# A change to a kernel

A Trainium2 kernel in raw Bass. Each change is traced through the code before it is run; then its result is given, and at the end why.

## The inputs

From the reference program:

~~~python
D_MODEL = 1024
BATCH = 1
SEQ = 256
DEPTH = 2
MEM_LEN = 256
ATTN_HEADS = 8
ATTN_WIDTH = D_MODEL // 2
ATTN_HEAD_DIM = ATTN_WIDTH // ATTN_HEADS
POOL_GROUPS = 4
POOL_WIDTH = D_MODEL // 4
POOL_GROUP_DIM = POOL_WIDTH // POOL_GROUPS
POOL_WINDOWS = (2, 4, 8, 16)
CONV_GROUPS = 4
CONV_WIDTH = D_MODEL // 4
CONV_K = 3
MIX_WIDTH = ATTN_WIDTH + POOL_WIDTH + CONV_WIDTH
IN_SPLIT_WIDTHS = (ATTN_WIDTH, ATTN_WIDTH, ATTN_WIDTH, POOL_WIDTH, CONV_WIDTH, CONV_WIDTH, CONV_WIDTH)
IN_PROJ_WIDTH = sum(IN_SPLIT_WIDTHS)
DILATED_BRANCHES = ((128, 1), (512, 4), (2048, 16))
MAX_WINDOW = 2048
Q_BLOCK = 128
NEG_INF = -1e30
REL_BUCKETS = 32
REL_MAX_DIST = 128
XATTN_HEADS = 4
XATTN_HEAD_DIM = 128
XATTN_WIDTH = XATTN_HEADS * XATTN_HEAD_DIM
D_FF_DENSE = 2816
N_EXPERTS = 8
TOP_K = 2
D_FF_EXPERT = 3584
N_DENSE = (DEPTH + 1) // 2
N_MOE = DEPTH // 2
EPS = 1e-6
kernel_name = "hybrid_dilated_pool_conv_moe_trunk"
_drawn_inputs = setup_inputs
def setup_inputs(seed: int = 0) -> dict:
    key = jax.random.key(seed)
    ks = jax.random.split(key, 24)
    f32 = jnp.float32
    def w(k, shape, fan_in):
        return jax.random.normal(k, shape, f32) * (fan_in ** -0.5)
    def gain(k, shape):
        return 1.0 + 0.02 * jax.random.normal(k, shape, f32)
    return {
        "x": jax.random.normal(ks[0], (BATCH, SEQ, D_MODEL), f32),
        "mem": jax.random.normal(ks[1], (BATCH, MEM_LEN, D_MODEL), f32),
        "rel_bias": 0.5 * jax.random.normal(ks[2], (REL_BUCKETS, ATTN_HEADS), f32),
        "mem_norm_g": gain(ks[3], (D_MODEL,)),
        "mix_norm_g": gain(ks[4], (DEPTH, D_MODEL)),
        "w_in": w(ks[5], (DEPTH, D_MODEL, IN_PROJ_WIDTH), D_MODEL),
        "conv_w": w(ks[6], (DEPTH, CONV_K, CONV_WIDTH), CONV_K),
        "pool_w": w(ks[7], (DEPTH, POOL_GROUPS, POOL_GROUP_DIM, POOL_GROUP_DIM), POOL_GROUP_DIM),
        "pool_scale": gain(ks[8], (DEPTH, POOL_WIDTH)) + 0.1 * jax.random.normal(ks[9], (DEPTH, POOL_WIDTH), f32),
        "w_out": w(ks[10], (DEPTH, MIX_WIDTH, D_MODEL), MIX_WIDTH),
        "xattn_norm_g": gain(ks[11], (DEPTH, D_MODEL)),
        "wq_x": w(ks[12], (DEPTH, D_MODEL, XATTN_WIDTH), D_MODEL),
        "wkv_x": w(ks[13], (DEPTH, D_MODEL, 2 * XATTN_WIDTH), D_MODEL),
        "wo_x": w(ks[14], (DEPTH, XATTN_WIDTH, D_MODEL), XATTN_WIDTH),
        "ffn_norm_g": gain(ks[15], (DEPTH, D_MODEL)),
        "w13_dense": w(ks[16], (N_DENSE, D_MODEL, 2 * D_FF_DENSE), D_MODEL),
        "w2_dense": w(ks[17], (N_DENSE, D_FF_DENSE, D_MODEL), D_FF_DENSE),
        "router_w": w(ks[18], (N_MOE, D_MODEL, N_EXPERTS), D_MODEL),
        "w13_moe": w(ks[19], (N_MOE, N_EXPERTS, D_MODEL, 2 * D_FF_EXPERT), D_MODEL),
        "w2_moe": w(ks[20], (N_MOE, N_EXPERTS, D_FF_EXPERT, D_MODEL), D_FF_EXPERT),
        "final_norm_g": gain(ks[21], (D_MODEL,)),
    }
def setup_inputs(seed=0):
    import zlib
    import numpy as np
    out = dict(_drawn_inputs(seed))
    spreads = {}
    factors = {'mem_norm_g': 4.799, 'xattn_norm_g': 8.0, 'final_norm_g': 7.555, 'ffn_norm_g': 3.043}
    for name, (base, spread) in spreads.items():
        noise = np.random.default_rng([zlib.crc32(name.encode()), seed]).standard_normal(out[name].shape)
        drawn = base * np.exp(spread * noise) if base else spread * noise
        out[name] = __import__('jax').numpy.asarray(drawn.astype(out[name].dtype))
    for name, factor in factors.items():
        out[name] = (out[name] * factor).astype(out[name].dtype)
    return out
~~~

## The kernel

This version passes the check below. Parts that the changes do not touch are left out, as marked.

~~~python
from contextlib import ExitStack
import numpy as np
import concourse.bass as bass
from concourse import mybir
F32, F32R, I32, BF16 = mybir.dt.float32, mybir.dt.float32r, mybir.dt.int32, mybir.dt.bfloat16
ACT = mybir.ActivationFunctionType
ALU = mybir.AluOpType
AX = mybir.AxisListType
P = 128
D = 1024
KD = D // P
T = 256
NT = T // P
DEPTH = 2
EPS = 1e-6
HEADS, DH = 8, 64
PAIRS = HEADS // 2
WINDOWS = ((128, 1), (512, 4), (2048, 16))
BUCKETS, MAX_DIST = 32, 128
MASKED = -1e30
XHEADS, XDH = 4, 128
XSCALE = XDH ** -0.5
IN_W = 2560
FD = 2816
FE = 3584
NE = 8
OVER = 3
ITEMS = NE + OVER
FT = 512
UNIT = 2048
RAW = 6
SPLIT = 3
LAYER_UNITS = 22
DENSE_UNITS = 33
ITEM_UNITS = 6 * (FE // FT)
DENSE_STEPS = FD // FT
DENSE_TURNS = DENSE_STEPS + 1
ITEM_STEPS = FE // FT
MOE_BASE = DEPTH * LAYER_UNITS + DENSE_UNITS
SKEW_W, SKEW_P = 384, 32
def _bucket(dist):
    exact = BUCKETS // 2
    d = np.maximum(dist, 1).astype(np.float32)
    large = exact + (np.log(d / exact) / np.log(MAX_DIST / exact) * (BUCKETS - exact)).astype(np.int32)
    large = np.minimum(large, BUCKETS - 1)
    return np.where(dist < exact, dist, large).astype(np.int32)
def shape_constants():
# ... lines 48 to 64 left out
    less8 = np.tile(np.arange(NE, dtype=np.float32) - NE, (P, NT, 1))
    return {"bias_table": table, "pool_inv": inv, "mats": mats, "less8": less8}
def unit(w, k0, kn, c0, cn):
    rows = w[k0 * P:(k0 + kn) * P, c0:c0 + cn]
    return rows.reshape(kn, P, cn).transpose(1, 0, 2).reshape(P, kn * cn)
def layer_units(w_in, w_out, wkv, wq, wo):
    q, k, v = (list(range(512 * i, 512 * (i + 1))) for i in range(3))
    u, b, c, h = (list(range(1536 + 256 * i, 1792 + 256 * i)) for i in range(4))
    w_in = w_in[:, v + q + k + u + c + h + b]
    out = [unit(w_in, 4 * m, 4, c * 512, 512) for c in range(IN_W // 512) for m in range(2)]
    out += [unit(w_out, k, 4, c * 512, 512) for c, k in ((0, 4), (1, 4), (0, 0), (1, 0))]
    out += [unit(wkv, 4 * m, 4, 0, 512) for m in range(2)]
    out += [unit(wq, 4 * m, 4, 0, 512) for m in range(2)]
    out += [unit(wkv, 4 * m, 4, 512, 512) for m in range(2)]
    return np.stack(out + [unit(wo, 0, 4, c * 512, 512) for c in range(2)])
def up_blocks(w13, col, width):
    return [unit(w13, 4 * m, 4, col, width) for m in range(2)]
def down_blocks(w2, j):
    return [unit(w2, 4 * j + 2 * m, 2, 0, D) for m in range(2)]
def swiglu_units(w13, w2, ff):
    steps = ff // FT
    out = up_blocks(w13, ff, FT) + up_blocks(w13, 0, FT)
    for j in range(1, steps):
        out += up_blocks(w13, ff + j * FT, FT) + up_blocks(w13, j * FT, FT) + down_blocks(w2, j - 1)
    return np.stack(out + down_blocks(w2, steps - 1))
def dense_units(w13, w2):
    c, f = DENSE_STEPS * FT, FT // 2
    full = swiglu_units(w13, w2, FD)
    part = [unit(w13, 0, KD, FD + c, f), unit(w13, 0, KD, c, f)]
    return np.stack([*full[:-2], *part, *full[-2:], unit(w2, 4 * DENSE_STEPS, 2, 0, D)])
def weight_blocks(given):
    blocks = {"layer_units": np.stack([layer_units(given["w_in"][l], given["w_out"][l], given["wkv_x"][l],
                                                   given["wq_x"][l], given["wo_x"][l]) for l in range(DEPTH)])}
    blocks["dense_units"] = dense_units(given["w13_dense"][0], given["w2_dense"][0])
    w13, w2 = given["w13_moe"][0], given["w2_moe"][0]
    blocks["moe_units"] = np.concatenate([swiglu_units(w13[e], w2[e], FE) for e in range(NE)])
    return blocks
class Chain:
    def __init__(self, eng, sem):
        self.eng, self.sem, self.n = eng, sem, 0
    def step(self, ins):
        ins.then_inc(self.sem, 1)
        self.n += 1
        return ins
    def wait(self):
        self.eng.wait_ge(self.sem, self.n)
    def link(self, ins):
        self.step(ins)
        self.wait()
class Stream:
    def __init__(self, first, rounds, off):
        self.halves, self.rounds, self.off = first * 2, rounds, off
    def upto(self, u, half=1):
        return self.halves + (2 * u + half + 1)
    def landed(self, u):
        return (self.rounds + ((self.off + u) // RAW + 1)) * 16
    def slot(self, u):
        return (self.off + u) % RAW
    def split(self, u):
        return (self.off + u) % SPLIT
def units_from(first):
    return Stream(first, first // RAW, first % RAW)
def layer_stream(l):
    return units_from(l * (LAYER_UNITS + DENSE_UNITS))
def item_stream(i, u=0, rounds=0):
    return Stream(i * ITEM_UNITS + (u + MOE_BASE), i * (ITEM_UNITS // RAW) + (rounds + MOE_BASE // RAW), MOE_BASE % RAW)
def build(nc, io):
    with ExitStack() as ctx:
        _build(nc, io, ctx)
def _build(nc, io, ctx):
    def sb(name, shape, dt=F32):
        return ctx.enter_context(nc.sbuf_tensor(name, shape, dt))
    sems = {}
    def sem(name):
        if name not in sems:
            sems[name] = ctx.enter_context(nc.semaphore(name))
        return sems[name]
# ... lines 142 to 184 left out
    top = sb("top", [P, 8, NT])
# ... lines 186 to 188 left out
    first = sb("first", [P, OVER + 2])
# ... lines 190 to 194 left out
    S = prob[:, 0, 0:NT * P].rearrange("p (t r) -> p t r", t=NT)
    bank = [ctx.enter_context(nc.psum_tensor(f"bank{i}", [P, 512], F32)) for i in range(8)]
    skew = nc.dram_tensor("skew", [HEADS, SKEW_P, SKEW_W], F32, kind="Internal")
    sent = nc.dram_tensor("sent", [(ITEMS + 1) * P, D], F32, kind="Internal").ap()
    done = nc.dram_tensor("done", [ITEMS * P, D], F32, kind="Internal").ap()
    above = pool_a[:, 0, 0:NT * NE * NE].rearrange("p (t a b) -> p t a b", t=NT, a=NE)
    level = pool_a[:, 1, 0:NT * NE * NE].rearrange("p (t a b) -> p t a b", t=NT, a=NE)
    earlier = pool_b[:, 0, 0:NE * NE].rearrange("p (a b) -> p a b", a=NE)
# ... lines 203 to 211 left out
    mean, half_mean, lnv, r0, newton, rstd = (norm_s[:, i, :] for i in range(6))
    ident = mats[:, 0, :]
    before = counts[:, 0, :]
# ... lines 215 to 235 left out
    last_sT = xT_hi[:, 4, :]
# ... lines 237 to 239 left out
    def banks4(b):
        return bank[b][:, :].rearrange("p (k t) -> p k t", t=P)
    block = ctx.enter_context(nc.Block())
    def used(eng, st, u):
        eng.wait_ge(sem("unit_used"), st.upto(u) + 2 * SPLIT)
    def hold(eng, name, count):
        eng.wait_ge(sem(name), count)
        eng.sem_inc(sem("held"), 1)
    @block.sync
    def _(sp):
        def load(st, u, src, width=UNIT):
            hold(sp, "raw_free", st.upto(u))
            sp.dma_start(raw[:, st.slot(u), 0:width], src).then_inc(sem(f"raw{st.slot(u)}"), 16)
# ... lines 253 to 293 left out
        for t in range(NT):
            for half in range(2):
                s = slice(half * 512, (half + 1) * 512)
                sp.wait_ge(sem("xn_ready"), 4 * (3 * DEPTH + 1) + 2 * t + half + 1)
                sp.dma_start(io["out"][0, t * P:(t + 1) * P, s], xn[:, t, s]).then_inc(sem("out_done"), 16)
        sp.wait_ge(sem("out_done"), 32 * NT)
    @block.gpsimd
    def _(pool):
        def load_gain(m, row):
            pool.wait_ge(sem("xn_ready"), m * 4)
            pool.dma_start(g_row[:, :], row.rearrange("(o d) -> o d", o=1).broadcast_to([P, D]))\
                .then_inc(sem("gain_in"), 16)
# ... lines 306 to 339 left out
        def place(c, t):
            return bass.IndirectOffsetOnAxis(ap=row_i[:, c, t:t + 1], axis=0)
        def fetch(i):
            pool.dma_start(xg, sent[i * P:(i + 1) * P, :]).then_inc(sem("xg_in"), 16)
        def send_back(i):
            pool.wait_ge(sem("rows_sb"), 2 * (i + 2))
            pool.dma_start(done[i * P:(i + 1) * P, :], y_sb).then_inc(sem("rows_out"), 16)
            pool.wait_ge(sem("rows_out"), 16 * (i + 1))
            pool.sem_inc(sem("y_free"), 1)
# ... lines 349 to 389 left out
    def _(act):
        def hi(st, u, which=(0, 1), free=None):
            act.wait_ge(sem(f"raw{st.slot(u)}"), st.landed(u))
            n = UNIT // 2
            for half in which:
                act.wait_ge(sem("unit_used"), st.upto(*free) + 2 * SPLIT if free else st.upto(u, half))
                act.activation(w_hi[:, st.split(u), half, :], raw[:, st.slot(u), half * n:(half + 1) * n], ACT.Copy)\
                    .then_inc(sem("unit_hi"), 1)
        def hi_whole(st, u):
            act.wait_ge(sem(f"raw{st.slot(u)}"), st.landed(u))
            act.wait_ge(sem("unit_used"), st.upto(u))
            act.activation(w_hi[:, st.split(u), :, :].rearrange("p a n -> p (a n)"), raw[:, st.slot(u), :], ACT.Copy)\
                .then_inc(sem("unit_hi"), 2)
        def square(m, t, half, src, scratch=None):
            s = slice(half * 512, (half + 1) * 512)
            out = xn[:, t, s] if scratch is None else scratch[:, half, :]
            act.activation(out, src[t][:, s], ACT.Square, accum_out=ss[:, t, half:half + 1])\
                .then_inc(sem("square"), 1)
        def squares_of_sum(m, n, t, half, scratch=None):
            act.wait_ge(sem("x_part"), 4 * n + 2 * t + half + 1)
            square(m, t, half, x_tiles, scratch)
        def guess(m, t):
            act.wait_ge(sem("square"), 4 * m + 2 * t + 2)
            act.wait_ge(sem("half_mean"), NT * m + t + 1)
            act.activation(lnv[:, t:t + 1], ss[:, t, 1:2], ACT.Ln, scale=1.0 / D, bias=half_mean[:, t:t + 1])\
                .then_inc(sem("ln_act"), 1)
            act.wait_ge(sem("ln_act"), NT * m + t + 1)
            act.activation(r0[:, t:t + 1], lnv[:, t:t + 1], ACT.Exp, scale=-0.5).then_inc(sem("rstd_guess"), 1)
        def turned_hi(m, t, banks, dst):
            for half in range(2):
                act.wait_ge(sem("xT_mm"), m * 4 + 2 * t + half + 1)
                act.activation(dst[:, 4 * half:4 * half + 4, t * P:(t + 1) * P], banks4(banks[half]), ACT.Copy)\
                    .then_inc(sem("xT_hi"), 1)
        def norm_of_sum(m, n, banks, st, u):
            squares_of_sum(m, n, 0, 0)
            squares_of_sum(m, n, 0, 1)
            guess(m, 0)
            hi(st, u, which=(0,))
            squares_of_sum(m, n, 1, 0)
            turned_hi(m, 0, banks[0:2], xT_hi)
            hi(st, u, which=(1,))
            squares_of_sum(m, n, 1, 1)
            guess(m, 1)
            hi(st, u + 1)
            turned_hi(m, 1, banks[2:4], xT_hi)
        def silu_tiles(width, tiles, g_bank):
            for t in range(tiles):
                act.activation(hid[:, t, 0:width], bank[g_bank + t][:, 0:width], ACT.Silu)\
                    .then_inc(sem("silu"), 1)
        def hidT_hi(width, tiles, g_bank):
            for t in range(tiles):
                n = width // P
                act.activation(yT_hi[:, 0:n, t * P:(t + 1) * P], banks4(g_bank + t)[:, 0:n, :], ACT.Copy)\
                    .then_inc(sem("hidT_hi"), 1)
# ... lines 444 to 455 left out
        for l in range(DEPTH):
# ... lines 457 to 474 left out
            for b in range(2):
                act.activation(qk[:, 0, 2 * b:2 * b + 2, :], bank[4 + b][:, :].rearrange("p (c t) -> p c t", c=2),
                               ACT.Copy, scale=DH ** -0.5).then_inc(sem("q_sb"), 1)
            hi(st, 6)
            hi(st, 7)
            for h in range(HEADS):
                act.wait_ge(sem("logits"), l * HEADS + h + 1)
                for t, (a, b) in enumerate(((0, P), (P, 3 * P))):
                    act.activation(prob[:, h % 2, a:b], prob[:, h % 2, a:b], ACT.Exp, bias=nmx[:, h % 2, t:t + 1],
                                   accum_out=den[:, t, h:h + 1]).then_inc(sem("exp"), 1)
                if h == 2:
# ... lines 486 to 494 left out
            for b in range(2):
                act.activation(yT_hi[:, 4 + b, :], bank[6][:, b * T:(b + 1) * T], ACT.Copy, scale=pool_s[:, b:b + 1])\
                    .then_inc(sem("pool_hi"), 1)
            hi(st, 12)
# ... lines 499 to 517 left out
            hi(st, 20)
            if l == DEPTH - 1:
                act.wait_ge(sem("mats_in"), 16)
                act.activation(counts[:, :, :], mats[:, 1:3, :], ACT.Copy).then_inc(sem("counts"), 1)
                act.wait_ge(sem("router_in"), 32)
                act.activation(router_parts[:, :, 0:NE], router[:, :, :], ACT.Copy).then_inc(sem("router_hi"), 1)
            for h in range(XHEADS):
# ... lines 525 to 527 left out
                for t in range(NT):
                    act.activation(prob[:, h % 2, t * T:(t + 1) * T], bank[2 + h % 2][:, t * T:(t + 1) * T], ACT.Exp,
                                   scale=XSCALE, bias=nmx[:, h % 2, t:t + 1],
                                   accum_out=den[:, t, h:h + 1]).then_inc(sem("xexp"), 1)
                if h == 0:
# ... lines 533 to 538 left out
            for t in range(NT):
                act.wait_ge(sem("xyT_mm"), l * 2 + t + 1)
                act.activation(yT_hi[:, 0:4, t * P:(t + 1) * P], banks4(4 + t), ACT.Copy).then_inc(sem("xyT_hi"), 1)
            if l == DEPTH - 1:
                m, n = 3 * l + 3, 3 * l + 1
                squares_of_sum(m, n, 0, 0, spare)
# ... lines 545 to 552 left out
                for t in range(NT):
                    act.wait_ge(sem("rms"), t + 1)
                    act.activation(xn[:, t, :], xn[:, t, :], ACT.Copy, scale=rstd[:, t:t + 1]).then_inc(sem("rows_normed"), 1)
                hi(st, 23, which=(1,))
            else:
                norm_of_sum(3 * l + 3, 3 * l + 1, (4, 5, 6, 7), st, 23)
            if l < 1:
                st = units_from(LAYER_UNITS)
                hi(st, 3)
                act.preload_act_table(ACT.Silu)
                hi(st, 4)
                hi(st, 5)
# ... lines 565 to 576 left out
                        hi(st, e + 7)
                e = 6 * DENSE_STEPS - 2
                act.wait_ge(sem("hidT_mm"), DENSE_STEPS)
                hidT_hi(FT, NT, 2)
                hi(st, e + 1)
                hi(st, e + 2)
                used(act, st, e + 1)
                silu_tiles(FT // 2, NT, 2)
                act.preload_act_table_set("natural_log_exp_and_others")
                hi(st, e + 3)
                act.wait_ge(sem("hidT_mm"), DENSE_STEPS + 1)
                hidT_hi(FT // 2, NT, 2)
                hi(st, e + 4)
                hi(st, e + 5)
                norm_of_sum(4, 2, (0, 1, 2, 3), st, e + 6)
        act.wait_ge(sem("top_diff"), 1)
        for t in range(NT):
            act.activation(top[:, 2, t:t + 1], top[:, 1, t:t + 1], ACT.Exp, scale=rstd[:, t:t + 1]).then_inc(sem("top_exp"), 1)
        hi(layer_stream(DEPTH - 1), 24)
        act.preload_act_table(ACT.Silu)
        def gathered_hi(i):
            for b in range(2):
                act.wait_ge(sem("gather_mm"), i * 2 + b + 1)
                act.activation(xgT_hi[:, 4 * b:4 * b + 4, :], banks4(6 + b), ACT.Copy).then_inc(sem("gather_hi"), 1)
        def rows_out(i):
            act.wait_ge(sem("unit_used"), i * (2 * ITEM_UNITS) + 2 * (MOE_BASE + SPLIT))
            act.wait_ge(sem("y_free"), i)
            for col in range(2):
                act.activation(y_sb[:, col * 512:(col + 1) * 512], bank[4 + col][:, :], ACT.Copy)\
                    .then_inc(sem("rows_sb"), 1)
        def item(i, first=False):
            st = item_stream(i)
            def turned_hidden(j):
                act.wait_ge(sem("hidT_mm"), i * ITEM_STEPS + (j + 1) + DENSE_TURNS)
                act.activation(hT_hi[j % 2], banks4(3), ACT.Copy).then_inc(sem("hidT_hi"), 1)
            if not first:
                hi_whole(st, 0)
                hi_whole(st, 1)
                rows_out(i)
                hi_whole(st, 2)
            for u in range(3, 6):
                hi_whole(st, u)
            used(act, st, 3)
            silu_tiles(FT, 1, 2)
            hi_whole(st, 6)
            for j in range(1, ITEM_STEPS):
                e = 6 * j - 2
                turned_hidden(j - 1)
                for u in range(e + 3, e + 6):
                    hi_whole(st, u)
                used(act, st, e + 3)
                silu_tiles(FT, 1, 2)
                hi_whole(st, e + 6)
                if j < ITEM_STEPS - 1:
                    hi_whole(st, e + 7)
                    hi_whole(st, e + 8)
            turned_hidden(ITEM_STEPS - 1)
            hi_whole(st, ITEM_UNITS - 1)
            gathered_hi(i + 1)
        act.sem_inc(sem("rows_sb"), 2)
        gathered_hi(0)
        item(0, first=True)
        with act.Fori(1, NE) as i:
            item(i)
        act.wait_ge(sem("info_ready"), 1)
        n_items = act.value_load(info[0:1, 0:1], min_val=NE, max_val=ITEMS)
        with act.If(n_items > NE):
            item(NE)
            with act.If(n_items > NE + 1):
                item(NE + 1)
                with act.If(n_items > NE + 2):
                    item(NE + 2)
                act.nop()
            act.nop()
        act.nop()
        act.preload_act_table_set("natural_log_exp_and_others")
        act.wait_ge(sem("unit_used"), n_items * (2 * ITEM_UNITS) + 2 * (MOE_BASE + SPLIT))
        for col in range(2):
            act.activation(last_hi[:, col * 512:(col + 1) * 512], bank[4 + col][:, :], ACT.Copy).then_inc(sem("last_hi"), 1)
        for t in range(NT):
            for half in range(2):
                squares_of_sum(3 * DEPTH + 1, 3 * DEPTH - 1, t, half)
            guess(3 * DEPTH + 1, t)
    @block.vector
    def _(dve):
        c = Chain(dve, sem("dve_step"))
        def lo(st, u, which=(0, 1)):
            n = UNIT // 2
            for half in which:
                dve.wait_ge(sem("unit_hi"), st.upto(u, half))
                dve.tensor_tensor(w_lo[:, st.split(u), half, :], raw[:, st.slot(u), half * n:(half + 1) * n],
                                  w_hi[:, st.split(u), half, :].bitcast(F32), ALU.subtract)\
                    .then_inc(sem("raw_free"), 1)
        def lo_whole(st, u):
            dve.wait_ge(sem("unit_hi"), st.upto(u))
            dve.tensor_tensor(w_lo[:, st.split(u), :, :].rearrange("p a n -> p (a n)"), raw[:, st.slot(u), :],
                              w_hi[:, st.split(u), :, :].rearrange("p a n -> p (a n)").bitcast(F32), ALU.subtract)\
                .then_inc(sem("raw_free"), 2)
        def rest(out, src, hi_part):
            return dve.tensor_tensor(out, src, hi_part.bitcast(F32), ALU.subtract)
        def half_means(m, t):
            dve.wait_ge(sem("square"), 4 * m + 2 * t + 1)
            dve.tensor_scalar(half_mean[:, t:t + 1], ss[:, t, 0:1], 1.0 / D, EPS, ALU.mult, ALU.add)\
                .then_inc(sem("half_mean"), 1)
        def root(m, t, told=False):
# ... lines 682 to 688 left out
            c.link(dve.tensor_scalar(newton[:, a], newton[:, a], -0.5, 1.5, ALU.mult, ALU.add))
            last = dve.tensor_tensor(rstd[:, a], r0[:, a], newton[:, a], ALU.mult)
            if told:
                last.then_inc(sem("rms"), 1)
            else:
                c.link(last)
        def scaled(m, t, src):
            dve.wait_ge(sem("gain_in" if m else "first_gain_in"), 16 * m if m else 16)
            for half in range(2):
                s = slice(half * 512, (half + 1) * 512)
                dve.scalar_tensor_tensor(xn[:, t, s], src[t][:, s], rstd[:, t:t + 1], g_row[:, s],
                                         ALU.mult, ALU.mult).then_inc(sem("xn_ready"), 1)
        def turned_lo(m, t, banks, dst_hi, dst_lo):
            for half in range(2):
                dve.wait_ge(sem("xT_hi"), m * 4 + 2 * t + half + 1)
                s = (slice(None), slice(4 * half, 4 * half + 4), slice(t * P, (t + 1) * P))
                rest(dst_lo[s], banks4(banks[half]), dst_hi[s]).then_inc(sem("xT_lo"), 1)
        def add_part(t, half, b):
            s = slice(half * 512, (half + 1) * 512)
            dve.tensor_tensor(x[:, t, s], x[:, t, s], bank[b][:, :], ALU.add).then_inc(sem("x_part"), 1)
        def norm_of_sum(m, before, sums, banks, last, u, st):
            dve.wait_ge(sem("sum_mm"), before + 1)
            add_part(0, 0, sums[0])
            half_means(m, 0)
            dve.wait_ge(sem("sum_mm"), before + 2)
            add_part(0, 1, sums[2])
            root(m, 0)
            scaled(m, 0, x_tiles)
            if last[0] is None:
                dve.wait_ge(sem("sum_mm"), before + 3)
            else:
                used(dve, st, last[0])
            add_part(1, 0, sums[1])
            half_means(m, 1)
            turned_lo(m, 0, banks[0:2], xT_hi, xT_lo)
            used(dve, st, last[1])
            add_part(1, 1, sums[3])
            lo(st, u)
            root(m, 1)
            scaled(m, 1, x_tiles)
            turned_lo(m, 1, banks[2:4], xT_hi, xT_lo)
            lo(st, u + 1)
        def gate_tiles(width, tiles, silus, u_bank=0):
            for t in range(tiles):
                dve.wait_ge(sem("silu"), silus + (t + 1))
                dve.tensor_tensor(hid[:, t, 0:width], hid[:, t, 0:width], bank[u_bank + t][:, 0:width], ALU.mult)\
                    .then_inc(sem("hid_ready"), 1)
        def hidT_lo(width, tiles, g_bank, his):
            n = width // P
            for t in range(tiles):
                dve.wait_ge(sem("hidT_hi"), his + (t + 1))
                s = (slice(None), slice(0, n), slice(t * P, (t + 1) * P))
                rest(yT_lo[s], banks4(g_bank + t)[:, 0:n, :], yT_hi[s]).then_inc(sem("hidT_lo"), 1)
# ... lines 742 to 748 left out
        for t in range(NT):
            half_means(0, t)
            root(0, t)
            scaled(0, t, x_tiles)
        st = layer_stream(0)
        turned_lo(0, 0, (0, 1), xT_hi, xT_lo)
        lo(st, 0)
# ... lines 756 to 760 left out
        for l in range(DEPTH):
# ... lines 762 to 780 left out
            A, B = pool_a[:, :, 16:], pool_b[:, :, 16:]
            U = pool_u[:, :, 2:]
            def back(buf, k):
                return buf[:, :, 16 - k:16 - k + T]
# ... lines 785 to 905 left out
            lo(st, 22)
            if l == DEPTH - 1:
                m = 3 * l + 3
                def times_gain(t, half):
                    s = slice(half * 512, (half + 1) * 512)
                    dve.tensor_tensor(xn[:, t, s], x[:, t, s], g_row[:, s], ALU.mult).then_inc(sem("xn_ready"), 1)
# ... lines 912 to 960 left out
        def over_experts(ap):
            return ap.unsqueeze(2).broadcast_to([P, NT, NE])
# ... lines 963 to 976 left out
        c.link(dve.scalar_tensor_tensor(tmp8[:, :, :], rank, 1.0, mask[:, :, :], ALU.add, ALU.mult))
        dve.wait_ge(sem("mats_in"), 16)
        for t in range(NT):
            last = dve.tensor_scalar(S[:, t, :], iota, 1.0, tmp8[:, t, 0:1], ALU.add, ALU.is_equal)
        last.then_inc(sem("select"), 1)
        for t in range(NT):
            last = dve.tensor_scalar(last_S[:, t, :], iota, 1.0, tmp8[:, t, NE - 1:NE], ALU.add, ALU.is_equal)
        last.then_inc(sem("last_S"), 1)
        c.step(dve.tensor_scalar(last_in, tmp8[:, :, NE - 1], float(P), None, ALU.is_le))
        c.step(dve.tensor_scalar(sel1[:, :, :], place8, 0.0, None, ALU.is_equal))
        c.step(dve.tensor_scalar(sel2[:, :, :], place8, 1.0, None, ALU.is_equal))
        c.wait()
        c.link(dve.tensor_tensor(place8, sel2[:, :, :], sel1[:, :, :], ALU.subtract))
        c.link(dve.tensor_tensor(place8, place8, lg[:, :, :], ALU.mult))
        dve.tensor_reduce(top[:, 1, :], place8, AX.X, ALU.add).then_inc(sem("top_diff"), 1)
        lo(layer_stream(DEPTH - 1), 23)
        def gathered_lo(i):
            for b in range(2):
                dve.wait_ge(sem("gather_hi"), i * 2 + b + 1)
                rest(xgT_lo[:, 4 * b:4 * b + 4, :], banks4(6 + b), xgT_hi[:, 4 * b:4 * b + 4, :])\
                    .then_inc(sem("gather_lo"), 1)
        dve.wait_ge(sem("rank_mm"), 2)
        c.step(dve.tensor_scalar(over[:, :], bank[3][:, 0:NE], float(P), None, ALU.is_gt))
        c.step(dve.tensor_scalar(base[:, :], less8[:, 0, :], float(P), float(NE * P), ALU.mult, ALU.add))
        dve.wait_ge(sem("last_S"), 1)
        c.wait()
        c.step(dve.tensor_scalar(tmp8[:, :, :], tmp8[:, :, :], -1.0, None, ALU.add))
        c.step(dve.tensor_reduce(first[:, OVER + 1:OVER + 2], over[:, :], AX.X, ALU.add))
        c.step(dve.tensor_scalar(pick[:, 0, :], less8[:, 0, :], float(-NE), None, ALU.is_gt))
        c.wait()
        c.step(dve.tensor_tensor(over_earlier, earlier, over[:, :].unsqueeze(1).broadcast_to([P, NE, NE]), ALU.mult))
        c.step(dve.tensor_scalar(past, tmp8[:, :, :], float(P), None, ALU.is_ge))
        c.wait()
        c.step(dve.tensor_reduce(turn_of, over_earlier, AX.X, ALU.add))
        c.step(dve.tensor_scalar(pick[:, 0, :], pick[:, 0, :], first[:, OVER + 1:OVER + 2], float(P), ALU.mult, ALU.mult))
        c.step(dve.tensor_scalar(first[:, 0:1], first[:, OVER + 1:OVER + 2], float(NE), None, ALU.add))
        c.wait()
        gathered_lo(0)
        c.step(dve.tensor_scalar(second, turn_of, float(P), None, ALU.mult))
        c.step(dve.tensor_tensor(base[:, :], base[:, :], pick[:, 0, :], ALU.add))
        c.wait()
        c.step(dve.tensor_tensor(tmp8[:, :, :], tmp8[:, :, :], base[:, :].unsqueeze(1).broadcast_to([P, NT, NE]), ALU.add))
        c.step(dve.tensor_tensor(pick[:, :, :], turn_of.unsqueeze(1).broadcast_to([P, OVER, NE]), number, ALU.is_equal))
        c.step(dve.tensor_tensor(second, second, base[:, :], ALU.subtract))
        c.wait()
        c.step(dve.tensor_tensor(pick[:, :, :], pick[:, :, :], over[:, :].unsqueeze(1).broadcast_to([P, OVER, NE]), ALU.mult))
        c.wait()
        c.step(dve.tensor_tensor(past, past, second.unsqueeze(1).broadcast_to([P, NT, NE]), ALU.mult))
        c.step(dve.tensor_tensor(pick[:, :, :], pick[:, :, :], less8[:, 0, :].unsqueeze(1).broadcast_to([P, OVER, NE]),
                                 ALU.mult))
        c.wait()
        c.step(dve.tensor_tensor(tmp8[:, :, :], tmp8[:, :, :], past, ALU.add))
        c.step(dve.tensor_reduce(first[:, 1:OVER + 1], pick[:, :, :], AX.X, ALU.min))
        c.wait()
        c.step(dve.tensor_tensor(row8[:, 0, :, :], sel1[:, :, :], tmp8[:, :, :], ALU.mult))
        c.step(dve.tensor_tensor(row8[:, 1, :, :], sel2[:, :, :], tmp8[:, :, :], ALU.mult))
        c.step(dve.tensor_scalar(first[:, 1:OVER + 1], first[:, 1:OVER + 1], float(NE), float(NE - 1), ALU.add, ALU.min))
        c.wait()
        c.step(dve.tensor_reduce(row[:, :, :], row8, AX.X, ALU.add))
        dve.tensor_copy(info[0:1, :], first[0:1, :]).then_inc(sem("info_ready"), 1)
        c.wait()
        dve.tensor_copy(row_i[:, :, :], row[:, :, :]).then_inc(sem("rows_known"), 1)
        lo(layer_stream(DEPTH - 1), 24)
        def gates():
            dve.wait_ge(sem("top_exp"), NT)
            c.link(dve.tensor_scalar(top[:, 6, :], top[:, 2, :], 1.0, None, ALU.add))
            c.link(dve.reciprocal(top[:, 7, :], top[:, 6, :]))
            c.link(dve.tensor_tensor(top[:, 6, :], top[:, 2, :], top[:, 7, :], ALU.mult))
        def last_rows():
            dve.wait_ge(sem("last_sT_mm"), 1)
            dve.tensor_copy(last_sT, bank[5][:, 0:NT * P]).then_inc(sem("last_sT"), 1)
            c.step(dve.tensor_tensor(far_gate[:, 0, :], sel1[:, :, NE - 1], last_in, ALU.mult))
            c.step(dve.tensor_tensor(far_gate[:, 1, :], sel2[:, :, NE - 1], last_in, ALU.mult))
            c.wait()
            c.step(dve.tensor_tensor(far_gate[:, 0, :], far_gate[:, 0, :], top[:, 7, :], ALU.mult))
            c.step(dve.tensor_tensor(far_gate[:, 1, :], far_gate[:, 1, :], top[:, 6, :], ALU.mult))
            c.wait()
            c.link(dve.tensor_tensor(last_gate, far_gate[:, 0, :], far_gate[:, 1, :], ALU.add))
            c.step(dve.tensor_tensor(far_gate[:, 0, :], top[:, 7, :], far_gate[:, 0, :], ALU.subtract))
            dve.tensor_tensor(far_gate[:, 1, :], top[:, 6, :], far_gate[:, 1, :], ALU.subtract).then_inc(sem("far_gate"), 1)
        def item(i, first=False):
            st = item_stream(i)
            def gate(j):
                dve.wait_ge(sem("silu"), i * ITEM_STEPS + (j + 1) + NT * DENSE_TURNS)
                dve.tensor_tensor(hid[:, 0, :], hid[:, 0, :], bank[j % 2][:, :], ALU.mult).then_inc(sem("hid_ready"), 1)
            def turned_hidden(j):
                dve.wait_ge(sem("hidT_hi"), i * ITEM_STEPS + (j + 1) + NT * DENSE_TURNS)
                rest(hT_lo[j % 2], banks4(3), hT_hi[j % 2]).then_inc(sem("hidT_lo"), 1)
            for u in range(SPLIT if first else 0, 6):
                lo_whole(st, u)
            if first:
                gates()
                last_rows()
            gate(0)
            lo_whole(st, 6)
            for j in range(1, ITEM_STEPS):
                e = 6 * j - 2
                turned_hidden(j - 1)
                for u in range(e + 3, e + 6):
                    lo_whole(st, u)
                gate(j)
                lo_whole(st, e + 6)
                if j < ITEM_STEPS - 1:
                    lo_whole(st, e + 7)
                    lo_whole(st, e + 8)
            turned_hidden(ITEM_STEPS - 1)
            lo_whole(st, ITEM_UNITS - 1)
            gathered_lo(i + 1)
        item(0, first=True)
        with dve.Fori(1, NE) as i:
            item(i)
        dve.wait_ge(sem("info_ready"), 1)
        n_items = dve.value_load(info[0:1, 0:1], min_val=NE, max_val=ITEMS)
        with dve.If(n_items > NE):
            item(NE)
            with dve.If(n_items > NE + 1):
# ... lines 1093 to 1097 left out
        dve.nop()
        m = 3 * DEPTH + 1
        for col in range(2):
            s = slice(col * 512, (col + 1) * 512)
# ... lines 1102 to 1104 left out
        for t in range(NT):
            for col in range(2):
                s = slice(col * 512, (col + 1) * 512)
                dve.wait_ge(sem("last_out_mm"), NT * col + t + 1)
                dve.scalar_tensor_tensor(x[:, t, s], bank[2 * col + t][:, :], last_gate[:, t:t + 1], x[:, t, s],
                                         ALU.mult, ALU.add).then_inc(sem("x_part"), 1)
                if t and not col:
                    half_means(m, 0)
        root(m, 0)
# ... lines 1114 to 1118 left out
    def _(pe):
        def passes(out, hi_l, lo_l, hi_r, lo_r, start, stop):
            pe.matmul(out, hi_l, hi_r, start=start, stop=False, skip_group_check=True)
            pe.matmul(out, hi_l, lo_r, start=False, stop=False, skip_group_check=True)
            return pe.matmul(out, lo_l, hi_r, start=False, stop=stop, skip_group_check=True)
        def halves(st, u, which=(0, 1)):
            for half in which:
                pe.wait_ge(sem("raw_free"), st.upto(u, half) + 2 * RAW)
                yield half, w_hi[:, st.split(u), half, :], w_lo[:, st.split(u), half, :]
        def tokens_out(st, u, kn, width, xs, banks, first, last, which=(0, 1), tiles=None, count=True):
            x_hi, x_lo, k_x = xs
            n = kn // 2
            for half, h, lo_ in halves(st, u, which):
                for t in range(len(banks)) if tiles is None else tiles:
                    for k in range(n):
                        s, r = slice(k * width, (k + 1) * width), slice(t * P, (t + 1) * P)
                        kx = k_x + half * n + k
                        mm = passes(bank[banks[t]][:, 0:width], x_hi[:, kx, r], x_lo[:, kx, r], h[:, s], lo_[:, s],
                                    first and half == 0 and k == 0, last and half == 1 and k == n - 1)
                if count:
                    mm.then_inc(sem("unit_used"), 1)
            return mm
        def features_out(st, u, k0, xs, banks, first, last, which=(0, 1)):
            x_hi, x_lo = xs
            for half, h, lo_ in halves(st, u, which):
                for cb in range(4):
                    out = bank[banks[cb // 2]][:, (cb % 2) * T:(cb % 2) * T + T]
                    for k in range(2):
                        s, kx = slice(k * 512 + cb * P, k * 512 + (cb + 1) * P), k0 + 2 * half + k
                        mm = passes(out, h[:, s], lo_[:, s], x_hi[:, kx, :], x_lo[:, kx, :],
                                    first and half == 0 and k == 0 and cb % 2 == 0, last and half == 1 and k == 1)
                mm.then_inc(sem("unit_used"), 1)
        def turn_half(m, t, half, b):
            pe.wait_ge(sem("xn_ready"), m * 4 + 2 * t + half + 1)
            for k in range(4):
                a = (4 * half + k) * P
                mm = pe.transpose(bank[b][:, k * P:(k + 1) * P], xn[:, t, a:a + P], ident)
            mm.then_inc(sem("xT_mm"), 1)
        def turn_tile(m, t, banks):
            for half in range(2):
                turn_half(m, t, half, banks[half])
        def turned(m, t, half):
            pe.wait_ge(sem("xT_lo"), m * 4 + 2 * t + half + 1)
        def project(st, u, m, xs, sums, norm_banks):
            for t in range(NT):
                for col in range(2):
                    banks = sums[2 * col:2 * col + 2]
                    first = u == 20
                    if t == 0:
                        tokens_out(st, u + col, 4, 512, xs, banks, first, True, tiles=(t,), count=False)\
                            .then_inc(sem("sum_mm"), 1)
                    elif col == 0:
                        tokens_out(st, u, 4, 512, xs, banks, first, True, tiles=(t,))
                    else:
                        tokens_out(st, u + 1, 4, 512, xs, banks, first, True, which=(0,), tiles=(t,))
                        turn_tile(m, 0, norm_banks[0:2])
                        tokens_out(st, u + 1, 4, 512, xs, banks, first, True, which=(1,), tiles=(t,))
        def tile_by_tile(st, u, m, banks, norm_banks):
            lower, upper = (xT_hi, xT_lo, 0), (xT_hi, xT_lo, 4)
# ... lines 1178 to 1188 left out
        pe.sem_inc(sem("unit_used"), 2 * SPLIT)
# ... lines 1190 to 1194 left out
        for l in range(DEPTH):
# ... lines 1196 to 1320 left out
            def up(st, u, between, width, xs, banks):
                for m in range(2):
                    if m == 1 and between is not None:
                        between()
                    tokens_out(st, u + m, 4, width, (xs[0], xs[1], 4 * m), banks, m == 0, m == 1)
            def turn(width, tiles):
                for t in range(tiles):
                    for k in range(width // P):
                        mm = pe.transpose(bank[2 + t][:, k * P:(k + 1) * P], hid[:, t, k * P:(k + 1) * P], ident)
                mm.then_inc(sem("hidT_mm"), 1)
            def down(st, u, m, first=False, tiles=(0, 1), count=True):
                for half, h, lo_ in halves(st, u):
                    k = 2 * m + half
                    for t in tiles:
                        r = slice(t * P, (t + 1) * P)
                        for col in range(2):
                            s = slice(col * 512, (col + 1) * 512)
                            mm = passes(bank[4 + 2 * col + t][:, :], yT_hi[:, k, r], yT_lo[:, k, r], h[:, s], lo_[:, s],
                                        first and k == 0, False)
                    if count:
                        mm.then_inc(sem("unit_used"), 1)
            def down_short(st, u, t, col):
                s, r = slice(col * 512, (col + 1) * 512), slice(t * P, (t + 1) * P)
                for half, h, lo_ in halves(st, u):
                    mm = passes(bank[4 + 2 * col + t][:, :], yT_hi[:, half, r], yT_lo[:, half, r], h[:, s], lo_[:, s],
                                False, half == 1)
                if t and col:
                    mm.then_inc(sem("unit_used"), 2)
                else:
                    mm.then_inc(sem("sum_mm"), 1)
            if l < 1:
# ... lines 1352 to 1354 left out
                for j in range(1, DENSE_STEPS):
# ... lines 1356 to 1358 left out
                    def turn_step():
                        pe.wait_ge(sem("hid_ready"), j * NT)
                        turn(FT, NT)
                    up(st, e, turn_step, FT, xs, (0, 1))
                    pe.wait_ge(sem("hidT_lo"), j * NT)
                    up(st, e + 2, None, FT, xs, (2, 3))
                    down(st, e + 4, 0, first=j == 1)
                    down(st, e + 5, 1)
                e = 6 * DENSE_STEPS - 2
# ... lines 1368 to 1383 left out
                down_short(st, e + 4, 1, 1)
        m = 3 * DEPTH
        pe.wait_ge(sem("router_lo"), 1)
        turn_half(m, 1, 0, 6)
        for t in range(NT):
            for k in range(KD):
                if k % 4 == 0:
                    turned(m, t, k // 4)
                for part in (xT_hi, xT_lo):
                    mm = pe.matmul(bank[0][:, t * 2 * NE:(t + 1) * 2 * NE], part[:, k, t * P:(t + 1) * P],
                                   router_parts[:, k, :], start=(k == 0 and part is xT_hi),
                                   stop=(k == KD - 1 and part is xT_lo))
            if t == 0:
                turn_half(m, 1, 1, 7)
        mm.then_inc(sem("router_mm"), 1)
        def idle_turns(n):
            for _ in range(n):
                pe.matmul(bank[2][:, :], xT_hi[:, 0, 0:P], xT_hi[:, 0:2, :].rearrange("p k t -> p (k t)"),
                          start=True, stop=True, skip_group_check=True)
        idle_turns(6)
        pe.wait_ge(sem("counts"), 1)
        pe.wait_ge(sem("mask"), 1)
        pe.matmul(bank[1][:, 0:NE], before, mask_h[:, 0, :], start=True, stop=True)
        pe.matmul(bank[1][:, NE:2 * NE], ones, mask_h[:, 0, :], start=True, stop=False)
        pe.matmul(bank[1][:, NE:2 * NE], before, mask_h[:, 1, :], start=False, stop=True).then_inc(sem("rank_mm"), 1)
        pe.matmul(bank[3][:, 0:NE], ones, mask_h[:, 0, :], start=True, stop=False)
        pe.matmul(bank[3][:, 0:NE], ones, mask_h[:, 1, :], start=False, stop=True).then_inc(sem("rank_mm"), 1)
        idle_turns(3)
        pe.wait_ge(sem("rows_normed"), NT)
        pe.wait_ge(sem("select"), 1)
        for b in range(2):
            for k in range(4):
                a = (4 * b + k) * P
                for t in range(NT):
                    mm = pe.matmul(bank[6 + b][:, k * P:(k + 1) * P], xn[:, t, a:a + P], S[:, t, :],
                                   start=(t == 0), stop=(t == NT - 1))
            mm.then_inc(sem("gather_mm"), 1)
        pe.wait_ge(sem("last_S"), 1)
        for t in range(NT):
            mm = pe.transpose(bank[5][:, t * P:(t + 1) * P], last_S[:, t, :], ident)
        mm.then_inc(sem("last_sT_mm"), 1)
        def turn_rows(i):
            pe.wait_ge(sem("xg_in"), i * 16)
            for b in range(2):
                for k in range(4):
                    a = (4 * b + k) * P
                    mm = pe.transpose(bank[6 + b][:, k * P:(k + 1) * P], xg[:, a:a + P], ident)
                mm.then_inc(sem("gather_mm"), 1)
        gs = (xgT_hi, xgT_lo)
        def item(i):
            st = item_stream(i)
            def turn_hidden(j):
                pe.wait_ge(sem("hid_ready"), i * ITEM_STEPS + (j + 1) + NT * DENSE_TURNS)
                for k in range(FT // P):
                    mm = pe.transpose(bank[3][:, k * P:(k + 1) * P], hid[:, 0, k * P:(k + 1) * P], ident)
                mm.then_inc(sem("hidT_mm"), 1)
            def down_unit(u, j, m):
                for half, h, lo_ in halves(st, u):
                    k = 2 * m + half
                    for col in range(2):
                        s = slice(col * 512, (col + 1) * 512)
                        mm = passes(bank[4 + col][:, :], hT_hi[j % 2][:, k, :], hT_lo[j % 2][:, k, :], h[:, s], lo_[:, s],
                                    j == 0 and k == 0, j == ITEM_STEPS - 1 and k == 3)
                    mm.then_inc(sem("unit_used"), 1)
            pe.wait_ge(sem("gather_lo"), i * 2 + 1)
            up(st, 0, lambda: pe.wait_ge(sem("gather_lo"), i * 2 + 2), FT, gs, (0,))
            up(st, 2, None, FT, gs, (2,))
            for j in range(1, ITEM_STEPS):
                e = 6 * j - 2
                up(st, e, lambda: turn_hidden(j - 1), FT, gs, (j % 2,))
                up(st, e + 2, None, FT, gs, (2,))
                if j == 1:
                    pe.wait_ge(sem("rows_sb"), i * 2 + 2)
                pe.wait_ge(sem("hidT_lo"), i * ITEM_STEPS + j + NT * DENSE_TURNS)
                down_unit(e + 4, j - 1, 0)
                if j == ITEM_STEPS - 1:
                    turn_hidden(j)
                down_unit(e + 5, j - 1, 1)
            turn_rows(i + 1)
            pe.wait_ge(sem("hidT_lo"), i * ITEM_STEPS + ITEM_STEPS + NT * DENSE_TURNS)
            down_unit(ITEM_UNITS - 2, ITEM_STEPS - 1, 0)
            down_unit(ITEM_UNITS - 1, ITEM_STEPS - 1, 1)
# ... lines 1466 to 1477 left out
        pe.nop()
        pe.wait_ge(sem("last_sT"), 1)
        for col in range(2):
            s = slice(col * 512, (col + 1) * 512)
            for part, name in ((last_hi, "last_hi"), (last_lo, "last_lo")):
                pe.wait_ge(sem(name), col + 1)
                for t in range(NT):
                    mm = pe.matmul(bank[2 * col + t][:, :], last_sT[:, t * P:(t + 1) * P], part[:, s],
                                   start=part is last_hi, stop=part is last_lo)
                    if part is last_lo:
                        mm.then_inc(sem("last_out_mm"), 1)
_INPUTS = ("x", "mem", "rel_bias", "mem_norm_g", "mix_norm_g", "w_in", "conv_w", "pool_w", "pool_scale", "w_out",
           "xattn_norm_g", "wq_x", "wkv_x", "wo_x", "ffn_norm_g", "w13_dense", "w2_dense", "router_w", "w13_moe",
           "w2_moe", "final_norm_g")
_CUT = ("w_in", "w_out", "wq_x", "wkv_x", "wo_x", "w13_dense", "w2_dense", "w13_moe", "w2_moe")
def kernel(**inputs):
# ... lines 1494 to 1502 left out
    for name, a in given.items():
        arrays[f"in_{name}"] = a
        io[name] = nc.dram_tensor(f"in_{name}", a.shape, mybir.dt.from_np(a.dtype), kind="ExternalInput").ap()
    io["out"] = nc.dram_tensor("out", (1, T, D), F32, kind="ExternalOutput").ap()
# ... lines 1507 to 1510 left out
~~~

## The check

Each version is built for the chip and then run in the instruction-level simulator with its race detector on. The run must end, and the outputs must be finite and agree with the reference within bounds. A version can fail by a data race, a semaphore race, a deadlock, NaN or inf, wrong values, a read of memory that it has not written, or a refusal by the build. The simulator fills memory that was never written with NaN and refuses most reads of bytes that still belong to an earlier tile.

## Change 1, to the kernel above

~~~diff
--- before.py
+++ after.py
@@ -589,11 +589,7 @@
                 hi(st, e + 4)
                 hi(st, e + 5)
                 norm_of_sum(4, 2, (0, 1, 2, 3), st, e + 6)
-        act.wait_ge(sem("top_diff"), 1)
-        for t in range(NT):
-            act.activation(top[:, 2, t:t + 1], top[:, 1, t:t + 1], ACT.Exp, scale=rstd[:, t:t + 1]).then_inc(sem("top_exp"), 1)
         hi(layer_stream(DEPTH - 1), 24)
-        act.preload_act_table(ACT.Silu)
         def gathered_hi(i):
             for b in range(2):
                 act.wait_ge(sem("gather_mm"), i * 2 + b + 1)
@@ -635,6 +631,10 @@
             gathered_hi(i + 1)
         act.sem_inc(sem("rows_sb"), 2)
         gathered_hi(0)
+        act.wait_ge(sem("top_diff"), 1)
+        for t in range(NT):
+            act.activation(top[:, 2, t:t + 1], top[:, 1, t:t + 1], ACT.Exp, scale=rstd[:, t:t + 1]).then_inc(sem("top_exp"), 1)
+        act.preload_act_table(ACT.Silu)
         item(0, first=True)
         with act.Fori(1, NE) as i:
             item(i)
@@ -989,9 +989,8 @@
         c.link(dve.tensor_tensor(place8, sel2[:, :, :], sel1[:, :, :], ALU.subtract))
         c.link(dve.tensor_tensor(place8, place8, lg[:, :, :], ALU.mult))
         dve.tensor_reduce(top[:, 1, :], place8, AX.X, ALU.add).then_inc(sem("top_diff"), 1)
-        lo(layer_stream(DEPTH - 1), 23)
-        def gathered_lo(i):
-            for b in range(2):
+        def gathered_lo(i, which=(0, 1)):
+            for b in which:
                 dve.wait_ge(sem("gather_hi"), i * 2 + b + 1)
                 rest(xgT_lo[:, 4 * b:4 * b + 4, :], banks4(6 + b), xgT_hi[:, 4 * b:4 * b + 4, :])\
                     .then_inc(sem("gather_lo"), 1)
@@ -1011,7 +1010,7 @@
         c.step(dve.tensor_scalar(pick[:, 0, :], pick[:, 0, :], first[:, OVER + 1:OVER + 2], float(P), ALU.mult, ALU.mult))
         c.step(dve.tensor_scalar(first[:, 0:1], first[:, OVER + 1:OVER + 2], float(NE), None, ALU.add))
         c.wait()
-        gathered_lo(0)
+        gathered_lo(0, (0,))
         c.step(dve.tensor_scalar(second, turn_of, float(P), None, ALU.mult))
         c.step(dve.tensor_tensor(base[:, :], base[:, :], pick[:, 0, :], ALU.add))
         c.wait()
@@ -1021,6 +1020,8 @@
         c.wait()
         c.step(dve.tensor_tensor(pick[:, :, :], pick[:, :, :], over[:, :].unsqueeze(1).broadcast_to([P, OVER, NE]), ALU.mult))
         c.wait()
+        gathered_lo(0, (1,))
+        lo(layer_stream(DEPTH - 1), 23)
         c.step(dve.tensor_tensor(past, past, second.unsqueeze(1).broadcast_to([P, NT, NE]), ALU.mult))
         c.step(dve.tensor_tensor(pick[:, :, :], pick[:, :, :], less8[:, 0, :].unsqueeze(1).broadcast_to([P, OVER, NE]),
                                  ALU.mult))
@@ -1043,8 +1044,6 @@
             c.link(dve.reciprocal(top[:, 7, :], top[:, 6, :]))
             c.link(dve.tensor_tensor(top[:, 6, :], top[:, 2, :], top[:, 7, :], ALU.mult))
         def last_rows():
-            dve.wait_ge(sem("last_sT_mm"), 1)
-            dve.tensor_copy(last_sT, bank[5][:, 0:NT * P]).then_inc(sem("last_sT"), 1)
             c.step(dve.tensor_tensor(far_gate[:, 0, :], sel1[:, :, NE - 1], last_in, ALU.mult))
             c.step(dve.tensor_tensor(far_gate[:, 1, :], sel2[:, :, NE - 1], last_in, ALU.mult))
             c.wait()
@@ -1065,8 +1064,8 @@
             for u in range(SPLIT if first else 0, 6):
                 lo_whole(st, u)
             if first:
-                gates()
-                last_rows()
+                dve.wait_ge(sem("last_sT_mm"), 1)
+                dve.tensor_copy(last_sT, bank[5][:, 0:NT * P]).then_inc(sem("last_sT"), 1)
             gate(0)
             lo_whole(st, 6)
             for j in range(1, ITEM_STEPS):
@@ -1074,6 +1073,10 @@
                 turned_hidden(j - 1)
                 for u in range(e + 3, e + 6):
                     lo_whole(st, u)
+                if first and j == 2:
+                    gates()
+                if first and j == 3:
+                    last_rows()
                 gate(j)
                 lo_whole(st, e + 6)
                 if j < ITEM_STEPS - 1:
@@ -1400,7 +1403,7 @@
             for _ in range(n):
                 pe.matmul(bank[2][:, :], xT_hi[:, 0, 0:P], xT_hi[:, 0:2, :].rearrange("p k t -> p (k t)"),
                           start=True, stop=True, skip_group_check=True)
-        idle_turns(6)
+        idle_turns(4)
         pe.wait_ge(sem("counts"), 1)
         pe.wait_ge(sem("mask"), 1)
         pe.matmul(bank[1][:, 0:NE], before, mask_h[:, 0, :], start=True, stop=True)
@@ -1408,7 +1411,7 @@
         pe.matmul(bank[1][:, NE:2 * NE], before, mask_h[:, 1, :], start=False, stop=True).then_inc(sem("rank_mm"), 1)
         pe.matmul(bank[3][:, 0:NE], ones, mask_h[:, 0, :], start=True, stop=False)
         pe.matmul(bank[3][:, 0:NE], ones, mask_h[:, 1, :], start=False, stop=True).then_inc(sem("rank_mm"), 1)
-        idle_turns(3)
+        idle_turns(2)
         pe.wait_ge(sem("rows_normed"), NT)
         pe.wait_ge(sem("select"), 1)
         for b in range(2):
~~~

### Trace

1. Hunks in order.
- ACT: the `top_diff` wait, the two `top_exp` activations and the Silu preload leave their place before and after `hi(layer_stream(DEPTH - 1), 24)`.
- ACT: the same lines return after `gathered_hi(0)`. They touch `top[:, 1]`, `top[:, 2]` and `rstd`.
- DVE: `lo(..., 23)` is removed after `top_diff`, and `gathered_lo` gains `which`.
- DVE: `gathered_lo(0, (0,))` replaces the whole call.
- DVE: `gathered_lo(0, (1,))` and `lo(..., 23)` come after the `pick * over` step.
- DVE: the `last_sT` copy leaves `last_rows` and stands in `item` before `gate(0)`.
- DVE: `gates()` moves to j == 2 and `last_rows()` to j == 3 of item 0.
- PE: `idle_turns` goes from 6 to 4 and from 3 to 2 (bank 2).

2. Weight stream numbers. `layer_stream(1)` is `units_from(55)`, so units 23 and 24 are global 78 and 79, and `MOE_BASE` is 77. Does `hi(24)` need something that now comes later? It waits for `unit_used` at 110 + 49 = 159 and 160. PE adds an initial 6, so 160 means 154 halves, units 0 to 76, all of which belong to the layers. Split slot 79 % 3 = 1 was held by unit 76. PE finishes unit 76 before the router, independently of `top_diff`. The raw data is in slot 79 % 6 = 1, last held by unit 73, whose `lo` precedes this section. `hi(24)` can therefore run first.

3. Order of `raw_free`. DVE still emits 22, then 23, then 24, then item 0 units 3, 4 and so on. Each count keeps its meaning. `lo(23)` waits for `unit_hi`, raised by ACT's `hi` of that unit, whose second half `hi(st, 23, which=(1,))` is printed well before. SP's load of unit 84 into raw slot 0 waits for `lo(78)`. It starts later, but nothing DVE awaits before `lo(23)` depends on that load.

4. Can the three engines wait in a circle? Before its first `gathered_lo`, DVE has raised `select`, `last_S` and `top_diff`, and has waited for `rank_mm` 2. PE reaches the gather after `counts`, `mask`, `rows_normed` and `select`, and raises `gather_mm` 1 and 2. ACT runs `hi(24)`, then waits for `gather_mm` 1 and 2 and raises `gather_hi` 1 and 2, and only then waits for `top_diff`. DVE's waits for `gather_hi` 1 and later 2 are met without any later DVE action. PE's item 0 waits for `gather_lo` 1, for unit 77's `raw_free`, and in `between` for `gather_lo` 2; the second half of `up` then needs unit 78. DVE supplies 2 and then unit 78 in that order. No cycle.

5. `gather_lo` values. The default `which` gives items 1 onward both halves. Item 0 gives 1 then 2. PE for i = 0 waits for 1 and 2; for i = 1 it waits for 3 and 4, supplied by `gathered_lo(1)` at the end of item 0. The totals agree.

6. Do the later writes of `xgT_lo[:, 4:8]` and `w_lo` slot 0 destroy a live DVE temporary? The views are partly in left-out lines. Values created between the old and new places, such as `second` and `pick`, would in the passing version have overwritten `xgT_lo` or `w_lo` after they were filled, before PE consumed them. Values created earlier and still live, such as `sel1`, `sel2` and `tmp8`, already survived the old writes. Neither class can overlap those destinations in a version with right results.

7. DVE read-after-write, where the Trainium skill's VectorE page says its drain is no visibility fence. The new block stands after `c.wait()`, which covers `pick`, `second`, `tmp8` and all previous steps. The following `past * second` reads only values already waited for. The moved functions keep their inner `c.link` and `c.wait` calls, and `Chain.n` follows emission order. Item code inside `Fori` has `first=False` and adds no chain steps.

8. ACT now writes `xgT_hi` possibly before `top_diff`. Which readers lost their order? The write waits for `gather_mm`, which follows `select`, so everything on DVE before `select` is ordered. Between `select` and `top_diff` DVE touches `last_S`, `last_in`, `sel1`, `sel2`, `place8`, `lg`, `tmp8`, `top[:, 1]` and constants. `last_S` is transposed by PE after the gather and could not share with `xgT_hi` before either. `sel1`, `sel2` and `last_in` are read later still, after the old `gathered_hi(0)`. Only `place8` and `lg` die at `top_diff`; where `place8` lies is in left-out lines. They are a few dozen bytes per partition. No printed line puts them in `xgT_hi`, so this remains a small residue.

9. The exponent itself. ACT reads `top[:, 1]` after `top_diff` 1 and `rstd`, which it already read for `rows_normed`. The next overwrite of `rstd` is the final norm, after `item(0)`, and DVE passes `top_exp` NT = 2 in `gates()` at j == 2 first. `gathered_hi` and `hi` use Copy, which the ScalarE page says appears in every table set. The Silu preload still precedes `silu_tiles` of item 0.

10. The moved gates. `ITEM_STEPS` = 3584 / 512 = 7, so j = 2 and j = 3 each occur once in item 0. At j = 2, `top_exp` is already due, since ACT issued it before `item(0)`. `gates()` writes `top` rows 6 and 7; `last_rows()` at j = 3 reads them after the links. Could `last_in` or `sel1` have been overwritten by the item? Besides the moved functions, item writes go to `hid`, `hT_hi`, `hT_lo`, weights, banks, `xgT`, `last_sT` (item 0) and `y_sb` (from item 1 on), and Pool's fetches go to `xg`. Their storage is partly left out, yet the old `last_rows` results `far_gate` and `last_gate` had to live through all items. `sel1` and `sel2` are indexed like tensors of their own; `last_in` is an unseen view.

11. Who waits for `far_gate`? The waiter is in left-out lines. Even if the Pool queue blocked on it before `fetch(1)`, DVE reaches j = 3 without Pool: PE first needs `xg_in` 16 in `turn_rows(1)`, after its j loop. A deadlock through it does not arise.

12. The `last_sT` copy. It waits for `last_sT_mm` 1 and precedes `gate(0)`. PE first writes bank 5 again in `down_unit` at j = 1, behind `hidT_lo`, which DVE raises in `turned_hidden(0)` after the copy. Its destination `xT_hi[:, 4, :]` is last read by the router matmuls; idle turns read rows 0 and 1 only. PE's final matmuls wait for `last_sT` 1. Order is kept.

13. PSUM. ACT may read bank 7 while DVE reads bank 6, which are different banks. DVE's half b waits for ACT's half b, so the pair never meets in one bank. `turn_rows(1)` rewrites bank 6 after item 0's last `hid_ready`, raised long after both reads. Item 0's `up` writes bank 0 only after `gather_lo` 1, which follows the router reads. Bank 3 is rewritten after `hid_ready`, behind the `over` read.

14. Fewer idle turns remove only `start=True` writes to bank 2 that carry no increment. Item 0 starts bank 2 anew with `first`. No wait counted them.

15. Weighing. The riskiest new access is ACT's write of `xgT_hi` before `top_diff`; the `gather_mm` wait behind `select` closes it apart from the unseen place of `place8`. Next is `last_in` read at j = 3. All counts and waits close on printed lines, so the forecast is that the version passes.

Verdict before the run: it passes the check (chance of passing: 88 in 100).

### Result

The version passed the check. It also gave the right result on a Trainium2 chip.

## Why change 1 passed

A near version failed with a data race:

~~~text
PsumBankConflict: PSUM bank conflict (core 0): DVE READ(bank5) and the earlier PE WRITE(bank5) both use PSUM bank 5, partitions 0-31, and nothing orders them: the earlier instruction is PE instruction #3202 and engine DVE is only synchronized with PE instructions through #3178.
Prior Instruction I-8205 :  PE Matmult out=[dt.float32@bank5_set:[[512, 128], [1, 512]]] in=[dt.float32r@w_hi_set+3584:[[6144, 128], [1, 512]], dt.float32r@yT_lo_set+256:[[2048, 128], [1, 128]]] start_tensor_calc=False stop_tensor_calc=False tile_size=(128, 128) tile_position=(0, 0)  update:S[unit_used]++1
[cut]
~~~

From that version to this one:

~~~diff
--- before.py
+++ after.py
@@ -1045,6 +1045,4 @@
             c.link(dve.tensor_tensor(top[:, 6, :], top[:, 2, :], top[:, 7, :], ALU.mult))
         def last_rows():
-            dve.wait_ge(sem("last_sT_mm"), 1)
-            dve.tensor_copy(last_sT, bank[5][:, 0:NT * P]).then_inc(sem("last_sT"), 1)
             c.step(dve.tensor_tensor(far_gate[:, 0, :], sel1[:, :, NE - 1], last_in, ALU.mult))
             c.step(dve.tensor_tensor(far_gate[:, 1, :], sel2[:, :, NE - 1], last_in, ALU.mult))
@@ -1066,4 +1064,7 @@
             for u in range(SPLIT if first else 0, 6):
                 lo_whole(st, u)
+            if first:
+                dve.wait_ge(sem("last_sT_mm"), 1)
+                dve.tensor_copy(last_sT, bank[5][:, 0:NT * P]).then_inc(sem("last_sT"), 1)
             gate(0)
             lo_whole(st, 6)
~~~

The case turns on when DVE takes the transposed `last_S` out of bank 5. PE puts it there before item 0. It next writes that bank in item 0's `down_unit(e + 4, j - 1, 0)` at j = 1, through `bank[4 + col]` with col = 1. That call stands behind PE's wait on `hidT_lo` for 0 + 1 + 2 * 6 = 13. DVE raises that count in `turned_hidden(0)`, which it issues after the `last_sT` copy that now stands before `gate(0)`. The code gives this order, and the PSUM page's rule is to guard by bank and quadrant.

The near version kept the copy in `last_rows()`, called at j = 3 by this version's code. By then nothing held PE off bank 5. In the message `w_hi_set+3584` is split slot 1, second half, column 512. DVE's last sync point, #3178, fits the end of unit 18. Twelve matmuls for unit 19 and twelve for unit 20 give #3202, so the write is likely the last pass of `down_unit(20, 2, 0)`. PE had also been overwriting the transposed selection since j = 1.

`gates()` and the rest of `last_rows()` read no PSUM, so running late they meet no bank conflict. `top_exp` is issued before ACT enters `item(0)`, and the `gather_mm` and `gather_hi` chain orders the earlier gather copies.

The trace in hindsight. The forecast was right. Step 12 decided it: it placed the `last_sT` copy before `turned_hidden(0)` and PE's first new bank 5 write behind `hidT_lo`. The near version's message confirms that this is the dangerous move. Steps 6, 8 and 10 rested on views in left-out lines (`place8`, `last_in` and others), and step 11 on an unseen waiter for `far_gate`. The passing run settles for the simulator that none of these raced, hung or spoiled values, and the chip run gave the right result.

To carry over. When work is deferred into a pipelined loop, check each PSUM read in it against the first trip on which TensorE reuses that bank, and find what orders this write behind the read, as here the VectorE increment of `hidT_lo`, issued after the read, that this write waits for.
